# A change to a kernel

A Trainium2 kernel in raw Bass. Each change is traced through the code before it is run; then its result is given, and at the end why.

## The inputs

From the reference program:

~~~python
D_MODEL = 1024
BATCH = 1
SEQ = 512
DEPTH = 2
CHUNK = 64
Q_BLOCK = 128
EPS = 1e-6
GDN_WIDTH = D_MODEL // 2
GDN_HEAD_DIM = 128
GDN_HEADS = GDN_WIDTH // GDN_HEAD_DIM
CONV_K = 4
FOX_WIDTH = D_MODEL - GDN_WIDTH
FOX_HEAD_DIM = 64
FOX_HEADS = FOX_WIDTH // FOX_HEAD_DIM
MEM_TOKENS = 256
MEM_HEADS = 4
MEM_HEAD_DIM = D_MODEL // MEM_HEADS
PEER_HEADS = 8
PEER_KEYS = 128
PEER_EXPERTS = PEER_KEYS * PEER_KEYS
PEER_QDIM = 256
PEER_HALF = PEER_QDIM // 2
PEER_TOPK = 16
PEER_TOKEN_BLOCK = 128
IN_COLS = 3 * GDN_WIDTH + GDN_WIDTH + 2 * GDN_HEADS + 3 * FOX_WIDTH + FOX_HEADS
kernel_name = "hybrid_gdn_fox_peer_trunk"
_drawn_inputs = setup_inputs
def setup_inputs(seed: int = 0) -> dict:
    key = jax.random.key(seed)
    ks = jax.random.split(key, 26)
    nrm = jax.random.normal
    D = D_MODEL
    def gain(k, n):
        return 1.0 + 0.02 * nrm(k, (DEPTH, n), jnp.float32)
    dt = jnp.exp(jax.random.uniform(ks[5], (DEPTH, GDN_HEADS), jnp.float32,
                                    minval=np.log(1e-3), maxval=np.log(1e-1)))
    return {
        "x": nrm(ks[0], (BATCH, SEQ, D), jnp.float32),
        "mem": nrm(ks[1], (BATCH, MEM_TOKENS, D), jnp.float32),
        "mix_norm": gain(ks[2], D),
        "w_in": nrm(ks[3], (DEPTH, D, IN_COLS), jnp.float32) * D ** -0.5,
        "conv_w": nrm(ks[4], (DEPTH, CONV_K, 1, 3 * GDN_WIDTH), jnp.float32) * CONV_K ** -0.5,
        "a_log": jnp.log(jax.random.uniform(ks[6], (DEPTH, GDN_HEADS), jnp.float32, minval=1.0, maxval=16.0)),
        "dt_bias": dt + jnp.log(-jnp.expm1(-dt)),
        "gdn_out_norm": gain(ks[7], GDN_HEAD_DIM),
        "fox_q_norm": gain(ks[8], FOX_HEAD_DIM),
        "fox_k_norm": gain(ks[9], FOX_HEAD_DIM),
        "fox_f_bias": 2.0 + 0.5 * nrm(ks[10], (DEPTH, FOX_HEADS), jnp.float32),
        "w_out": nrm(ks[11], (DEPTH, D, D), jnp.float32) * D ** -0.5,
        "xattn_norm": gain(ks[12], D),
        "mem_norm": gain(ks[13], D),
        "w_mq": nrm(ks[14], (DEPTH, D, D), jnp.float32) * D ** -0.5,
        "w_mkv": nrm(ks[15], (DEPTH, D, 2 * D), jnp.float32) * D ** -0.5,
        "mq_norm": gain(ks[16], MEM_HEAD_DIM),
        "mk_norm": gain(ks[17], MEM_HEAD_DIM),
        "w_mo": nrm(ks[18], (DEPTH, D, D), jnp.float32) * D ** -0.5,
        "ffn_norm": gain(ks[19], D),
        "w_pq": nrm(ks[20], (DEPTH, D, PEER_HEADS * PEER_QDIM), jnp.float32) * D ** -0.5,
        "sub_keys": nrm(ks[21], (DEPTH, 2, PEER_HEADS, PEER_KEYS, PEER_HALF), jnp.float32) * PEER_HALF ** -0.5,
        "expert_u": nrm(ks[22], (DEPTH, PEER_EXPERTS, D), jnp.float32) * D ** -0.5,
        "expert_v": nrm(ks[23], (DEPTH, PEER_EXPERTS, D), jnp.float32) * PEER_HEADS ** -0.5,
    }
def setup_inputs(seed=0):
    import zlib
    import numpy as np
    out = dict(_drawn_inputs(seed))
    spreads = {}
    factors = {'xattn_norm': 3.627, 'mem_norm': 3.042, 'mq_norm': 3.55, 'mk_norm': 3.547}
    for name, (base, spread) in spreads.items():
        noise = np.random.default_rng([zlib.crc32(name.encode()), seed]).standard_normal(out[name].shape)
        drawn = base * np.exp(spread * noise) if base else spread * noise
        out[name] = __import__('jax').numpy.asarray(drawn.astype(out[name].dtype))
    for name, factor in factors.items():
        out[name] = (out[name] * factor).astype(out[name].dtype)
    return out
~~~

## The kernel

This version passes the check below. Parts that the changes do not touch are left out, as marked.

~~~python
import concourse.bass as bass
import numpy as np
from concourse import mybir
from contextlib import ExitStack
P = 128
D = 1024
SEQ = 512
DEPTH = 2
NT = SEQ // P
DC = D // P
CH = 64
GH = 4
# ... lines 13 to 17 left out
PH = 8
TOPK = 16
CONV_K = 4
NEXP_HI = 128
EPS = 1e-6
N_PAIRS = 11
PAIR_VS, PAIR_OUT, PAIR_MQ, PAIR_MK, PAIR_MV, PAIR_MO, PAIR_PQ = 3, 4, 5, 6, 7, 8, 9
WCHUNKS = 4
NEG = -1e30
# ... lines 27 to 34 stand in the diff
PC = {}
_at = 0
for _name, _n in (("mix", DC), ("xattn", DC), ("mem", DC), ("ffn", DC), ("conv", 12 * CONV_K), ("gdn_out", 1),
                  ("fox_q", 1), ("fox_k", 1), ("mq", 2), ("mk", 2), ("dt", GH), ("a_log", GH), ("f_bias", FH)):
    PC[_name] = _at
    _at += _n
# ... lines 41 to 43 left out
CC = {}
_at = 0
for _name, _n in (("ident", P), ("ones", P), ("tri_chunk", P), ("tri", P), ("strict", P),
                  ("level", LEVELS * P), ("causal", P), ("iota", P), ("row", 2 * NROW - 1), ("row2", 2 * NROW - 2), ("bias", 6)):
# ... lines 48 to 50 left out
def constants():
# ... lines 52 to 57 left out
    put("ident", np.eye(P))
# ... lines 59 to 65 left out
    put("iota", np.broadcast_to(b, (P, P)))
# ... lines 67 to 69 left out
    put("bias", np.broadcast_to(np.array([EPS, 0.0, 0.0, 0.0, 0.0, 0.0]), (P, 6)))
    put_rows = c[0:NROW, CC["bias"]:]
    put_rows[:, 1] = [1.0] * 8 + [1.0 / FD] * 16
    put_rows[:, 2] = [np.log(P ** -0.5)] * 4 + [0.0] * 4 + [np.log(FD ** -0.5)] * 8 + [0.0] * 8
    return c
def trunk_kernel(nc, x, mem, weights, params, consts, keys, expert_u, expert_v, out):
# ... lines 76 to 82 stand in the diff
    with ctx:
        def sb(name, shape, dt=f32):
            return ctx.enter_context(nc.sbuf_tensor(name, shape, dt))
        def sem(name):
            return ctx.enter_context(nc.semaphore(name))
        X = sb("X", [P, NT, D])
# ... lines 89 to 93 left out
        sb("arena", [P, ARENA])
        par = sb("par", [P, NPAR])
        cst = sb("cst", [P, NCONST])
        stats = sb("stats", [P, 256])
        PS = ctx.enter_context(nc.psum_tensor("PS", [P, 8, 512], f32))
        ident = cst[:, CC["ident"]:CC["ident"] + P]
# ... lines 100 to 104 left out
        iota = cst[:, CC["iota"]:CC["iota"] + P]
# ... lines 106 to 118 left out
        def area(name, offset, *dims, dt=f32):
            n = int(np.prod(dims))
            assert offset + n <= ARENA, (name, offset, dims)
            return nc.alloc_sbuf_tensor_at(name, [P, *dims], dt, offset=base + 4 * offset)[:]
        def area_r(name, offset, *dims):
            return area(name, offset, *dims, dt=f32r)
        def along(v, n):
            a = v.shape[1]
            return v.rearrange("p (a o) -> p a o", o=1).to_broadcast([P, a, n])
# ... lines 128 to 174 left out
        nmax = sb("nmax", [P, 32])
        rsum = sb("rsum", [P, 32])
        rinv = sb("rinv", [P, 32])
        crow_all = area("crow_all", 2 * 1024, FH, SEQ)
        fq_hi, fq_lo, fk_hi = (area_r(name, 24 * RW + i * 4 * SEQ, 4, SEQ) for i, name in enumerate(("fq_hi", "fq_lo", "fk_hi")))
        fk_lo = area_r("fk_lo", 24 * RW + 12 * SEQ + NT * 512, 4, SEQ)
        memx = area("memx", 0, MT, D)
        memT = area("memT", 2048, DC, MEM)
        mem_hi, mem_lo = area_r("mem_hi", 16384, DC, MEM), area_r("mem_lo", 2048, DC, MEM)
        qx = area("qx", 4096, DC, SEQ)
        kx = area("kx", 8192, DC, MEM)
        vx = area("vx", 10240, MT, D)
        xtmp = area("xtmp", 12288, 8, 512)
        h_hi, h_lo = area_r("h_hi", 0, DC, SEQ), area_r("h_lo", 4096, DC, SEQ)
# ... lines 189 to 191 left out
        hot_own = area("hot", 8192, 2, 2, HOT * P)
        def hot(t, s):
            return hot_own[:, s] if s < 2 else scores[:, t, (s - 2) * 2 * HOT * P:(s - 1) * 2 * HOT * P].rearrange("p (k n) -> p k n", k=2)
        u_raw = area("u_raw", 10240, 2, DC * P)
        u_hi, u_lo = area_r("u_hi", 12288, 2, DC * P), area_r("u_lo", 14336, 2, DC * P)
        act_ring = area("act_ring", 16384, 2, SEQ)
        picked = area("picked", 17408, 3, P)
        digitf = area("digitf", 17792, 2, P)
        digits = area("digits", 18048, 2, P, dt=u32)
        gstage = area("gstage", 26624, NEXP_HI, P)
        rest = area("rest", 43008, 4, P)
# ... lines 203 to 220 stand in the diff
        w_free = [sem("w_free0"), sem("w_free1")]
        layer_left, cleared, layer_entered = sem("layer_left"), sem("cleared"), sem("layer_entered")
        local = []
        def lsem(name):
            s = sem(name)
            local.append(s)
            return s
        stage_done = lsem("stage_done")
        rstd_ready, hn_ready, transposed, gained = lsem("rstd_ready"), lsem("hn_ready"), lsem("transposed"), lsem("gained")
        pad_zeroed, proj_done, raw_stored, conv_done = lsem("pad_zeroed"), lsem("proj_done"), lsem("raw_stored"), lsem("conv_done")
        softarg, softexp, gate_cols = lsem("softarg"), lsem("softexp"), lsem("gate_cols")
        sq_ready, ss_done, rs_ready, normed = lsem("sq_ready"), lsem("ss_done"), lsem("rs_ready"), lsem("normed")
        cums_done, cums_stored, cols_ready = lsem("cums_done"), lsem("cums_stored"), lsem("cols_ready")
        gb_done, gb_stored = lsem("gb_done"), lsem("gb_stored")
        kq_done, kq_used, diff_ready, decay_ready, mask_ready = (lsem("kq_done"), lsem("kq_used"), lsem("diff_ready"),
                                                                 lsem("decay_ready"), lsem("mask_ready"))
        eg_ready, qd_ready = lsem("eg_ready"), lsem("qd_ready")
        lev_ready, p_done, p_stored = lsem("lev_ready"), lsem("p_done"), lsem("p_stored")
        inv_done, inv_stored = lsem("inv_done"), lsem("inv_stored")
        uw_done = lsem("uw_done")
        ws_done, vnew_ready = lsem("ws_done"), lsem("vnew_ready")
        chunk_done, state_ready, o_stored = lsem("chunk_done"), lsem("state_ready"), lsem("o_stored")
        att_done, max_ready, exp_ready, prob_ready = lsem("att_done"), lsem("max_ready"), lsem("exp_ready"), lsem("prob_ready")
        pt_done, pt_stored, pv_done, o_ready = lsem("pt_done"), lsem("pt_stored"), lsem("pv_done"), lsem("o_ready")
        ot_done, ot_stored = lsem("ot_done"), lsem("ot_stored")
        crow_saved, crow_loaded = lsem("crow_saved"), lsem("crow_loaded")
        fqk_hi_ready = lsem("fqk_hi_ready")
        gemm_done = lsem("gemm_done")
        xg_done, xg_stored = lsem("xg_done"), lsem("xg_stored")
        sc_done, sc_stored = lsem("sc_done"), lsem("sc_stored")
        gate_diff, gate_exp, picks_ready, pickT_done, pickT_stored = (lsem("gate_diff"), lsem("gate_exp"), lsem("picks_ready"),
                                                                      lsem("pickT_done"), lsem("pickT_stored"))
        x_hi_ready, x_lo_ready = lsem("x_hi_ready"), lsem("x_lo_ready")
# ... lines 254 to 259 stand in the diff
        v_loaded = [lsem(f"v_loaded{r}") for r in range(QUAD)]
        gate_loaded = [lsem("gate_loaded0"), lsem("gate_loaded1")]
        saved_loaded = [lsem("saved_loaded0"), lsem("saved_loaded1")]
        uhi_ready, ulo_ready, vhi_ready, vlo_ready = lsem("uhi_ready"), lsem("ulo_ready"), lsem("vhi_ready"), lsem("vlo_ready")
        act_done, gelu_done, wt_ready, whi_ready, wlo_ready = (lsem("act_done"), lsem("gelu_done"), lsem("wt_ready"),
                                                               lsem("whi_ready"), lsem("wlo_ready"))
        tile_used, y_done = lsem("tile_used"), lsem("y_done")
# ... lines 267 to 279 left out
        def _(sp):
            sp.dma_start(X[:], x.rearrange("(t p) d -> p t d", p=P)).then_inc(x_loaded, 16)
            with nc.sync.Fori(0, DEPTH) as l:
                w_layer = weights[bass.ds(l, 1)].rearrange("l q s p n -> (l q) s p n")
                with nc.sync.Fori(0, N_PAIRS) as q:
                    for s in range(2):
                        sp.wait_ge(w_free[s], l * N_PAIRS + q + 1)
                        sp.dma_start(wring[:, s].rearrange("p c n -> p (c n)"),
                                     w_layer[bass.ds(q, 1), s].rearrange("q p n -> (q p) n")).then_inc(w_loaded[s], 16)
                u_layer = expert_u[bass.ds(l, 1)].rearrange("l i p n -> (l i) p n")
                v_layer = expert_v[bass.ds(l, 1)].rearrange("l (i p) n -> p (l i) n", p=P)
                def load_u(n, slot):
                    sp.wait_ge(uhi_ready, n + 1)
                    sp.wait_ge(ulo_ready, n + 1)
                    sp.dma_start(u_raw[:, slot], u_layer[bass.ds(n, 1)].rearrange("i p n -> (i p) n")).then_inc(u_loaded[slot], 16)
                sp.wait_ge(stage_done, 4 * (S_NORM3 + 1))
                with nc.sync.Fori(0, NEXP_HI // 2) as j:
                    for slot in range(2):
                        load_u(j * 2 + slot, slot)
# ... lines 299 to 310 stand in the diff
                for r in range(QUAD):
                    load_v(r, r)
                sp.wait_ge(stage_done, 4 * (S_PICK + 1))
                for slot in range(2):
                    sp.wait_ge(act_saved[slot], 16 * NEXP_HI // 2)
                def load_pair(g, ks):
                    for k in ks:
                        half, r = k // QUAD, k % QUAD
                        if r == 0:
                            sp.wait_ge(wt_ready, g * PAIR + (k + 4))
                            load_gated(g * 2 + half, half)
                        sp.wait_ge(vhi_ready, g * PAIR + (k + 1))
                        sp.wait_ge(vlo_ready, g * PAIR + (k + 1))
                        load_v(g * PAIR + k, r)
                load_pair(0, range(QUAD, PAIR))
                with nc.sync.Fori(1, NEXP_HI // PAIR) as g:
                    load_pair(g, range(PAIR))
                sp.wait_ge(stage_done, 4 * (S_PEER + 1))
                layer_end(sp, l)
            sp.dma_start(out.rearrange("(t p) d -> p t d", p=P), X[:]).then_inc(out_stored, 16)
            sp.wait_ge(out_stored, 16)
        @block.tensor
        def _(pe):
            mm = nc.tensor.matmul
# ... lines 335 to 378 left out
            def row_sums(base, lhsTs, squares):
                for i, lhsT in enumerate(lhsTs):
                    pe.wait_ge(sq_ready, base + i + 1)
                    mm(PS[0:NROW, 0, :], lhsT, squares[:, (base + i) % 2, :], start=i == 0, stop=i == len(lhsTs) - 1).then_inc(ss_done, 1)
# ... lines 383 to 393 left out
            with nc.tensor.Fori(0, DEPTH) as l:
                pe.sem_inc(act_done, 2)
                pe.sem_inc(spread_done, 4)
                pe.sem_inc(w_used, WCHUNKS)
                pe.sem_inc(tile_used, QUAD)
# ... lines 399 to 428 left out
                for h in range(GH):
# ... lines 430 to 432 left out
                    mm(PS[:, bank, :], sel(h, GH), row_T[0:GH, :], start=True, stop=True).then_inc(gb_done, 1)
# ... lines 434 to 586 left out
                for i in range(MH):
                    pe.wait_ge(normed, 20 + i + 1)
                    mm(PS[:, 2 + i % 4, 0:MEM], sel(i, NROW), xtmp[0:NROW, 5, 0:MEM], start=True, stop=True).then_inc(bc_done, 1)
# ... lines 590 to 634 left out
                for t in range(NT):
                    if t >= 2:
                        pe.wait_ge(sc_stored, t - 1)
                    for k in range(16):
                        last = mm(PS[:, 4 * (t % 2) + k // 4, (k % 4) * P:(k % 4 + 1) * P], qp[:, k, t * P:(t + 1) * P], keys_sb[:, k, :],
# ... lines 640 to 642 left out
                def expert_acts(n, slot):
                    pe.wait_ge(uhi_ready, n + 3)
                    pe.wait_ge(ulo_ready, n + 3)
                    pe.wait_ge(gelu_done, n + 1)
                    for c in range(DC):
                        cs = slice(c * P, (c + 1) * P)
                        last = parts_product(PS[:, slot, :], u_hi[:, slot, cs], u_lo[:, slot, cs], h_hi[:, c, :], h_lo[:, c, :],
# ... lines 650 to 668 stand in the diff
                                pe.wait_ge(hot_ready, step + 1)
# ... lines 670 to 676 stand in the diff
                    r = k % QUAD
                    pe.wait_ge(vhi_ready, g * PAIR + (k + 1 + QUAD))
# ... lines 679 to 685 stand in the diff
                        if final:
                            last.then_inc(y_done, 1)
                    if not final:
                        last.then_inc(tile_used, 1)
                n_pairs = NEXP_HI // PAIR
                for k in range(PAIR):
                    expert_values(0, k, k == 0, False)
                with nc.tensor.Fori(1, n_pairs - 1) as g:
                    for k in range(PAIR):
                        expert_values(g, k, False, False)
                for k in range(PAIR):
                    expert_values(n_pairs - 1, k, False, k == PAIR - 1)
# ... lines 698 to 700 left out
        def _(act):
# ... lines 702 to 706 left out
            def rstd(base, tiles):
                cols = slice(base, base + tiles)
                fn(rstd_col[:, cols], ss_col[:, cols], ACT.Ln, bias=eps_col, scale=1.0 / D)
                act.drain()
                fn(rstd_col[:, cols], rstd_col[:, cols], ACT.Exp, bias=zero_col, scale=-0.5).then_inc(rstd_ready, tiles)
# ... lines 712 to 733 left out
            with nc.scalar.Fori(0, DEPTH) as l:
                act.dma_start(par[:], params[bass.ds(l, 1)].rearrange("l p n -> (l p) n")).then_inc(par_loaded, 16)
# ... lines 736 to 739 left out
                act.sem_inc(vhi_ready, QUAD)
# ... lines 741 to 745 left out
                with nc.scalar.Fori(0, PAIR_VS) as q:
                    for s in range(2):
                        split_w(l, q, s, LATE)
                        split_w(l, q + s, 1 - s, EARLY)
                        for m in range(4):
                            b = s * 4 + m
                            act.wait_ge(proj_done, q * 8 + (b + 1))
                            fn(raw[:, bass.ds(q * 8 + b, 1), 3:RW].rearrange("p o n -> p (o n)"), PS[:, b, :], ACT.Copy).then_inc(raw_stored, 1)
# ... lines 754 to 799 left out
                for h in range(GH):
                    if h >= 2:
                        act.wait_ge(qd_ready, h - 1)
                    fn(tmp[:, 6 + h % 2, :], gb[:, h, :], ACT.Exp).then_inc(eg_ready, 1)
# ... lines 804 to 928 left out
                def gelu_saved(n, half_n, slot, first=False):
                    if not first:
                        act.wait_ge(act_saved[slot], half_n * 16)
                    gelu(n, slot)
                    act.wait_ge(gelu_done, n + 3)
                    act.dma_start(acts_dram[bass.ds(n, 1)].rearrange("i p n -> (i p) n"), act_ring[:, slot]).then_inc(act_saved[slot], 16)
                def acts_step(j, slot, first=False, final=False):
                    if not final:
                        split_u(j * 2 + (slot + 2), j + 1, slot)
                    gelu_saved(j * 2 + slot, j, slot, first)
                def gates_store(t, i):
                    n = NEXP_HI // GATE_CHUNKS
                    act.dma_start(gates_dram[t, :, bass.ds(i * n, n), :].rearrange("j i t -> j (i t)"),
                                  gstage[:, bass.ds(i * n, n), :].rearrange("j i t -> j (i t)")).then_inc(gates_out, 16)
                split_u(0, 0, 0)
                split_u(1, 0, 1)
                for t in range(NT):
# ... lines 946 to 966 stand in the diff
                    fn(pickT[:, 0:3, :].rearrange("p k n -> p (k n)"), PS[:, 4, 0:3 * P], ACT.Copy).then_inc(pickT_stored, 1)
                    acts_step(pairs - 1 + j0, 1)
                    if t:
                        act.wait_ge(gates_out, 16 * GATE_CHUNKS * t)
                    def spread_pair(j, final=False):
                        for slot in range(2):
                            acts_step(j + (j0 + pairs), slot, final=final)
                            for m in range(HOTS_PER_U):
                                ring = slot * HOTS_PER_U + m
                                step = j * (2 * HOTS_PER_U) + ring
# ... lines 977 to 983 stand in the diff
                        spread_pair(U_SPREAD // 2 - 1, final=True)
                    act.wait_ge(spread_stored, 2 + (t + 1) * HOTS)
                stage_end(act, l, S_PICK)
                with nc.scalar.Fori(0, NEXP_HI // PAIR) as g:
                    def split_v(k):
                        act.wait_ge(v_loaded[k % QUAD], g * 32 + 16 * (k // QUAD) + 16)
                        act.wait_ge(tile_used, g * PAIR + (k + 1))
                        fn(v_hi[:, k % QUAD, :], v_raw[:, k % QUAD, :], ACT.Copy).then_inc(vhi_ready, 1)
                    def split_gated(k):
                        act.wait_ge(wt_ready, g * PAIR + (k + 9))
                        act.wait_ge(tile_used, g * PAIR + (k + 1))
                        fn(g_hi[:, k % QUAD, :], wt_ring[:, k % 2, :], ACT.Copy).then_inc(whi_ready, 1)
                    for k in range(PAIR):
# ... lines 997 to 1001 left out
        def _(dve):
            v = nc.vector
            def norm(base, src, tiles, gain, dst):
                def evacuate(t):
                    k = base + t
                    dve.wait_ge(transposed, k + 1)
                    for half in range(2):
                        last = v.tensor_tensor(dst[:, 4 * half:4 * half + 4, t * P:(t + 1) * P], heads(2 * (k % 2) + half),
                                               along(par[:, PC[gain] + 4 * half:PC[gain] + 4 * half + 4], P), ALU.mult)
                    last.then_inc(gained, 1)
                for t in range(tiles):
# ... lines 1013 to 1016 left out
                    v.tensor_scalar(hn[:, k % 2, :], src[:, t, :], rstd_col[:, k:k + 1], None, ALU.mult).then_inc(hn_ready, 1)
# ... lines 1018 to 1020 left out
            def add_residual(base):
                for s in range(2):
                    for t in range(NT):
                        dve.wait_ge(gemm_done, base + s * NT + t + 1)
                        xs = X[:, t, s * 512:(s + 1) * 512]
                        v.tensor_tensor(xs, PS[:, s * NT + t, :], xs, ALU.add)
            def norm_items(base, items, apply, buf, between=None):
                for i, item in enumerate(items):
                    if i >= 2:
                        dve.wait_ge(ss_done, base + i - 1)
                    v.tensor_tensor(buf[:, (base + i) % 2, :], item, item, ALU.mult).then_inc(sq_ready, 1)
                if between is not None:
                    between()
                for i in range(len(items)):
                    dve.wait_ge(bc_done, base + i + 1)
                    apply(i, PS[:, 2 + i % 4, :])
            def split_x(x0, dst, src, hi, step=1):
                for i in range(DC // step):
                    cs = slice(i * step, (i + 1) * step)
# ... lines 1040 to 1045 stand in the diff
                dve.sem_inc(wt_ready, PAIR)
                dve.sem_inc(vlo_ready, QUAD)
                dve.sem_inc(wlo_ready, 2)
                norm(0, X, NT, "mix", hT)
                stage_end(dve, l, S_NORM1)
                split_x(XP_MIX, x_lo, hT, x_hi)
                dve.wait_ge(pad_zeroed, 1)
                with v.Fori(0, 12) as m:
                    dve.wait_ge(raw_stored, m + 9)
                    row = raw[:, bass.ds(m, 1), :].rearrange("p o n -> p (o n)")
                    dst = conv[:, bass.ds(m, 1), :].rearrange("p o n -> p (o n)")
                    def tap(j):
                        return par[:, bass.ds(m * CONV_K + PC["conv"] + j, 1)]
                    v.tensor_scalar(dst, row[:, 0:SEQ], tap(0), None, ALU.mult)
                    for j in range(1, CONV_K):
                        dve.drain()
                        last = v.scalar_tensor_tensor(dst, row[:, j:j + SEQ], tap(j), dst, ALU.mult, ALU.add)
# ... lines 1063 to 1066 left out
                v.tensor_tensor(small[:, :, 0:4], small[:, :, 0:4], dtb, ALU.add)
                v.tensor_tensor(small[:, :, 8:16], small[:, :, 8:16], fbb, ALU.add)
                dve.drain()
                v.tensor_scalar(small[:, :, 8:16], small[:, :, 8:16], -1.0, None, ALU.mult)
                dve.drain()
                v.scalar_tensor_tensor(soft[:, :, 0:4], small[:, :, 0:4], -1.0, small[:, :, 0:4], ALU.mult, ALU.max)
                v.scalar_tensor_tensor(soft[:, :, 8:16], small[:, :, 8:16], -1.0, small[:, :, 8:16], ALU.mult, ALU.max)
# ... lines 1074 to 1090 left out
                def apply_qk(i, rs):
                    x_i = qk_items[i]
                    if i < 8:
                        v.tensor_tensor(x_i, x_i, rs, ALU.mult).then_inc(normed, 1)
                    else:
                        v.scalar_tensor_tensor(x_i, x_i, pcol("fox_q" if i < 12 else "fox_k"), rs, ALU.mult, ALU.mult).then_inc(normed, 1)
# ... lines 1097 to 1147 left out
                for n in range(SEQ // CH):
# ... lines 1149 to 1151 left out
                    v.tensor_tensor(v_new[rows, n % 2, :], u_tok[rows, t, :], PS[rows, n % 2, :], ALU.subtract).then_inc(vnew_ready, 1)
# ... lines 1153 to 1161 left out
                def apply_o(i, rs):
                    v.scalar_tensor_tensor(yT[:, i, :], o_T[:, i, :], pcol("gdn_out"), rs, ALU.mult, ALU.mult)
                    dve.drain()
                    v.tensor_tensor(yT[:, i, :], yT[:, i, :], raw[:, 12 + i, 3:RW], ALU.mult).then_inc(normed, 1)
# ... lines 1166 to 1172 left out
                def fox_close(t):
# ... lines 1174 to 1178 left out
                    v.tensor_tensor(tmp[:, 4 + t % 2, :].rearrange("p (h n) -> p h n", n=FD),
                                    PS[:, 4 + t % 2, :].rearrange("p (h n) -> p h n", n=FD),
                                    along(rinv[:, t * FH:(t + 1) * FH], FD), ALU.mult).then_inc(o_ready, 1)
                dve.wait_ge(crow_loaded, 16)
                for i in range(NT * FH):
# ... lines 1184 to 1194 left out
                    v.tensor_reduce(nmax[:, i:i + 1], s_i[:, 0:n], AX.X, ALU.max, negate=True).then_inc(max_ready, 1)
# ... lines 1196 to 1209 left out
                def x_square(i):
# ... lines 1211 to 1215 left out
                    v.tensor_tensor(xtmp[:, 2 * (k % 2):2 * (k % 2) + 2, 0:n], src, src, ALU.mult).then_inc(sq_ready, 1)
# ... lines 1217 to 1227 left out
                def mem_normalise(i):
# ... lines 1229 to 1232 left out
                    v.tensor_scalar(p_i, p_i, rinv[:, i:i + 1], None, ALU.mult).then_inc(prob_ready, 1)
                for i in range(NT * MH):
# ... lines 1235 to 1237 left out
                    v.tensor_scalar(nmax[:, i:i + 1], nmax[:, i:i + 1], (2 * P) ** -0.5, None, ALU.mult).then_inc(max_ready, 1)
# ... lines 1239 to 1245 left out
                norm(2 * NT + MT, X, NT, "ffn", hT)
# ... lines 1247 to 1258 left out
                for t in range(NT):
# ... lines 1260 to 1263 left out
                    for h in range(PH):
                        v.tensor_tensor(cand.rearrange("p (a b) -> p a b", b=TOPK), along(top[:, 2 * h, :], TOPK),
                                        over(top[:, 2 * h + 1, :], TOPK), ALU.add)
                        dve.drain()
                        top16(cand, cand2, best[:, h, :], besti[:, h, :])
                    dve.drain()
# ... lines 1270 to 1277 stand in the diff
                    v.tensor_copy(digitf[:], digits[:])
                    dve.drain()
                    for side in range(2):
                        side_hot = scores[:, t, :].rearrange("p (k a) -> p k a", a=TOPK)
                        v.tensor_tensor(side_hot, along(digitf[:, side, :], TOPK), over(iota[:, 0:TOPK], P), ALU.is_equal)
                        dve.drain()
                        for h in range(PH):
                            v.tensor_tensor(side_hot[:, h * TOPK:(h + 1) * TOPK, :], side_hot[:, h * TOPK:(h + 1) * TOPK, :],
                                            over(topf[:, 2 * h + side, :], TOPK), ALU.mult)
                        dve.drain()
                        v.tensor_reduce(picked[:, side, :], side_hot, AX.X, ALU.add)
                        dve.drain()
                    dve.wait_ge(gate_exp, t + 1)
                    gate = picked[:, 2, :].rearrange("p (h k) -> p h k", k=TOPK)
                    v.tensor_reduce(rsum[:, 0:PH], gate, AX.X, ALU.add)
# ... lines 1293 to 1304 stand in the diff
                                v.tensor_scalar(hot(t, k)[:, 0, es], iota, hi_key, gate_col, ALU.is_equal, ALU.mult)
# ... lines 1306 to 1311 stand in the diff
                        if r == 0:
                            dve.wait_ge(gate_loaded[half], g * 16 + 16)
# ... lines 1314 to 1324 stand in the diff
                        v.tensor_tensor(g_lo[:, k % QUAD, :], wt_ring[:, k % 2, :], g_hi[:, k % QUAD, :].bitcast(f32), ALU.subtract).then_inc(wlo_ready, 1)
# ... lines 1326 to 1340 stand in the diff
        def _(pool):
            g = nc.gpsimd
            pool.wait_ge(const_loaded, 16)
            def split_w(q, s, cols=512):
                for c in range(DC):
                    pool.wait_ge(w_hi_ready, q * (2 * DC) + (s * DC + c + 1))
                    g.tensor_tensor(w_lo[:, c % WCHUNKS, 0:cols], wring[:, s, c, 0:cols], w_hi[:, c % WCHUNKS, 0:cols].bitcast(f32),
                                    ALU.subtract).then_inc(w_lo_ready, 1)
# ... lines 1349 to 1351 left out
            with g.Fori(0, DEPTH) as l:
# ... lines 1353 to 1355 left out
                with g.Fori(0, PAIR_VS) as q:
# ... lines 1357 to 1363 left out
                for t in range(NT):
# ... lines 1365 to 1367 left out
                    g.tensor_tensor(grid(5), over(strict, GH), along(beta[:, cols], P), ALU.mult)
# ... lines 1369 to 1375 left out
                for h in range(GH):
                    pool.wait_ge(eg_ready, h + 1)
                    g.tensor_tensor(qd[:, h, :], conv[:, h, :], tmp[:, 6 + h % 2, :], ALU.mult).then_inc(qd_ready, 1)
                stage_end(pool, l, S_KQ)
                for k in range(4 * LEVELS):
# ... lines 1381 to 1386 left out
                    g.tensor_tensor(tmp[:, k % 2, :].rearrange("p (h n) -> p h n", n=P),
                                    A[:, t, :].rearrange("p (h n) -> p h n", n=P), over(level(k // 4), GH), ALU.mult).then_inc(lev_ready, 1)
# ... lines 1389 to 1392 left out
                for k, pairs in ((S_OUT1, [PAIR_OUT]), (S_NORM2, []), (S_XPROJ, [PAIR_MQ, PAIR_MK, PAIR_MV]), (S_XNORM, []), (S_XATT, []),
                                 (S_OUT2, [PAIR_MO]), (S_NORM3, [])):
                    for q in pairs:
# ... lines 1396 to 1398 left out
                pool.dma_start(keys_sb.rearrange("p k n -> p (k n)"), keys[bass.ds(l, 1)].rearrange("l p n -> (l p) n")).then_inc(keys_loaded, 16)
# ... lines 1400 to 1402 left out
                def split_u(n, slot):
                    pool.wait_ge(uhi_ready, n + 3)
                    g.tensor_tensor(u_lo[:, slot, :], u_raw[:, slot, :], u_hi[:, slot, :].bitcast(f32), ALU.subtract).then_inc(ulo_ready, 1)
                for slot in range(2):
                    split_u(slot, slot)
                stage_end(pool, l, S_PQ)
                with g.Fori(1, NEXP_HI // 2) as j:
# ... lines 1410 to 1415 stand in the diff
                for s in local:
                    pool.sem_clear(s)
                pool.sem_inc(cleared, 1)
def kernel(**inputs):
    import numpy as _np
# ... lines 1421 to 1428 left out
    for l in range(DEPTH):
        w = a["w_in"][l]
        small = _np.zeros((D, 512), w.dtype)
# ... lines 1432 to 1460 left out
~~~

## The check

Each version is built for the chip and then run in the instruction-level simulator with its race detector on. The run must end, and the outputs must be finite and agree with the reference within bounds. A version can fail by a data race, a semaphore race, a deadlock, NaN or inf, wrong values, a read of memory that it has not written, or a refusal by the build. The simulator fills memory that was never written with NaN and refuses most reads of bytes that still belong to an earlier tile.

## Change 1, to the kernel above

~~~diff
--- before.py
+++ after.py
@@ -27,8 +27,12 @@
 HOT = 4
 HOTS = P // HOT
 GATE_CHUNKS = 4
-U_PER_T = NEXP_HI // NT
 U_SPREAD = 16
+U_PICK = 20
+U_FIRST = NEXP_HI - (NT - 1) * (U_PICK + U_SPREAD)
+NG = NT - 1
+GATHERS = 4
+N_SLOTS = P
 HOTS_PER_U = HOTS // U_SPREAD
 QUAD = 4
 PAIR = 2 * QUAD
@@ -76,7 +80,7 @@
     f32, u32 = mybir.dt.float32, mybir.dt.uint32
     ALU, ACT, AX = mybir.AluOpType, mybir.ActivationFunctionType, mybir.AxisListType
     f32r = mybir.dt.float32r
-    gates_dram = nc.dram_tensor("gates_dram", (NT - 1, P, NEXP_HI, P), f32, kind="Internal").ap()
+    gates_dram = nc.dram_tensor("gates_dram", (NG - 1, P, NEXP_HI, P), f32, kind="Internal").ap()
     crow_dram = nc.dram_tensor("crow_dram", (FH, SEQ), f32, kind="Internal").ap()
     acts_dram = nc.dram_tensor("acts_dram", (NEXP_HI, P, SEQ), f32, kind="Internal").ap()
     ctx = ExitStack()
@@ -203,18 +207,26 @@
         cand = area("cand", 43520, 2 * P)
         cand2 = area("cand2", 43776, 2 * P)
         v_hi, v_lo = area_r("v_hi", 0, QUAD, D), area_r("v_lo", 4096, QUAD, D)
-        g_hi, g_lo = area_r("g_hi", 8192, QUAD, SEQ), area_r("g_lo", 10240, QUAD, SEQ)
-        wt_ring = area("wt_ring", 12288, 2, SEQ)
+        g_hi, g_lo = area_r("g_hi", 8192, QUAD, NG * P), area_r("g_lo", 9728, QUAD, NG * P)
+        wt_ring = area("wt_ring", 11264, 2, NG * P)
         v_raw = area("v_raw", 18432, QUAD, D)
-        saved_ring = [area("saved0", 22528, QUAD, SEQ), area("saved1", 13312, QUAD, SEQ)]
-        gate_ring = [area("gates0", 43008, NT - 1, QUAD * P), area("gates1", 15360, NT - 1, QUAD * P)]
+        saved_ring = [area("saved0", 22528, QUAD, NG * P), area("saved1", 12032, QUAD, NG * P)]
+        gate_ring = [area("gates0", 43008, NG - 1, QUAD * P), area("gates1", 13568, NG - 1, QUAD * P)]
+        v_rows = [area(f"v_row{r}", at, D) for r, at in enumerate((14592, 15616, 16640, 24576))]
+        act0 = area("act0", 24064, N_SLOTS)
+        w0 = area("w0", 24192, N_SLOTS)
         top = sb("top", [P, 16, TOPK])
         topi = sb("topi", [P, 16, TOPK], u32)
         topf = sb("topf", [P, 16, TOPK])
         best = sb("best", [P, PH, TOPK])
         besti = sb("besti", [P, PH, TOPK], u32)
         pickT = sb("pickT", [P, 3, P])
-        print("REMAIN", nc.sbuf_bytes_remaining)
+        gate0 = sb("gate0", [P, N_SLOTS])
+        row_index = sb("row_index", [P, N_SLOTS], u32)
+        places = sb("places", [P, 2])
+        own_place, layer_rows = places[:, 0:1], places[:, 1:2]
+        act_index = area("act_index", 24320, N_SLOTS, dt=u32)
+        place_f = area("place_f", 24448, N_SLOTS)
         x_loaded, const_loaded, out_stored = sem("x_loaded"), sem("const_loaded"), sem("out_stored")
         par_loaded, mem_loaded, keys_loaded = sem("par_loaded"), sem("mem_loaded"), sem("keys_loaded")
         w_loaded = [sem("w_loaded0"), sem("w_loaded1")]
@@ -254,6 +266,9 @@
         w_hi_ready, w_lo_ready, w_used = lsem("w_hi_ready"), lsem("w_lo_ready"), lsem("w_used")
         hot_ready, spread_done, spread_stored = lsem("hot_ready"), lsem("spread_done"), lsem("spread_stored")
         bc_done = lsem("bc_done")
+        index_ready, macs_done = lsem("index_ready"), lsem("macs_done")
+        act_gathered = [sem("act_gathered0"), sem("act_gathered1")]
+        row_gathered = [sem(f"row_gathered{r}") for r in range(GATHERS)]
         gates_out = lsem("gates_out")
         act_saved = [lsem("act_saved0"), lsem("act_saved1")]
         u_loaded = [lsem("u_loaded0"), lsem("u_loaded1")]
@@ -299,12 +314,12 @@
                 gates_by_row = gates_dram.rearrange("t p i c -> p t (i c)")
                 def load_gated(quad, half):
                     sp.dma_start(gate_ring[half], gates_by_row[:, :, bass.ds(quad * (QUAD * P), QUAD * P)]).then_inc(gate_loaded[half], 16)
-                    sp.dma_start(saved_ring[half], acts_dram[bass.ds(quad * QUAD, QUAD)].rearrange("i p n -> p i n")).then_inc(saved_loaded[half], 16)
+                    sp.dma_start(saved_ring[half], acts_dram[bass.ds(quad * QUAD, QUAD), :, P:SEQ].rearrange("i p n -> p i n")).then_inc(saved_loaded[half], 16)
                 def load_v(n, r):
                     sp.dma_start(v_raw[:, r], v_layer[:, bass.ds(n, 1), :].rearrange("p o n -> p (o n)")).then_inc(v_loaded[r], 16)
-                sp.wait_ge(picks_ready, NT)
-                sp.wait_ge(spread_done, 4 + (NT - 1) * HOTS)
-                sp.wait_ge(gates_out, 16 * GATE_CHUNKS * (NT - 1))
+                sp.wait_ge(picks_ready, NG)
+                sp.wait_ge(spread_done, 4 + (NG - 1) * HOTS)
+                sp.wait_ge(gates_out, 16 * GATE_CHUNKS * (NG - 1))
                 for slot in range(2):
                     sp.wait_ge(act_saved[slot], 16 * QUAD // 2)
                 load_gated(0, 0)
@@ -650,19 +665,23 @@
                                              c == 0, c == DC - 1)
                     last.then_inc(act_done, 1)
                 pe.wait_ge(sc_stored, NT - 1)
-                for t in range(NT):
-                    with nc.tensor.Fori(0, (U_PER_T - U_SPREAD) // 2 - 1) as j:
+                with nc.tensor.Fori(0, U_FIRST // 2) as j:
+                    for slot in range(2):
+                        expert_acts(j * 2 + slot, slot)
+                for t in range(NG):
+                    u0 = U_FIRST + t * (U_PICK + U_SPREAD)
+                    with nc.tensor.Fori(0, U_PICK // 2 - 1) as j:
                         for slot in range(2):
-                            expert_acts(j * 2 + (t * U_PER_T + slot), slot)
-                    expert_acts((t + 1) * U_PER_T - U_SPREAD - 2, 0)
+                            expert_acts(j * 2 + (u0 + slot), slot)
+                    expert_acts(u0 + U_PICK - 2, 0)
                     pe.wait_ge(picks_ready, t + 1)
                     for k in range(3):
                         last = nc.tensor.transpose(PS[:, 4, k * P:(k + 1) * P], picked[:, k, :], ident)
                     last.then_inc(pickT_done, 1)
-                    expert_acts((t + 1) * U_PER_T - U_SPREAD - 1, 1)
+                    expert_acts(u0 + U_PICK - 1, 1)
                     with nc.tensor.Fori(0, U_SPREAD // 2) as j:
                         for slot in range(2):
-                            expert_acts(j * 2 + ((t + 1) * U_PER_T - U_SPREAD + slot), slot)
+                            expert_acts(j * 2 + (u0 + U_PICK + slot), slot)
                             for m in range(HOTS_PER_U):
                                 ring = slot * HOTS_PER_U + m
                                 step = j * (2 * HOTS_PER_U) + (t * HOTS + ring)
@@ -670,7 +689,7 @@
                                 pe.wait_ge(spread_stored, step + 1)
                                 for e in range(HOT):
                                     es = slice(e * P, (e + 1) * P)
-                                    last = mm(PS[:, 5 + ring % 2, es], hot(t, ring % 4)[:, 1, es], hot(t, ring % 4)[:, 0, es], start=True, stop=True)
+                                    last = mm(PS[:, 5 + ring % 2, es], hot(t + 1, ring % 4)[:, 1, es], hot(t + 1, ring % 4)[:, 0, es], start=True, stop=True)
                                 last.then_inc(spread_done, 1)
                 stage_end(pe, l, S_PICK)
                 def expert_values(g, k, first, final):
@@ -679,7 +698,7 @@
                     pe.wait_ge(whi_ready, g * PAIR + (k + 1))
                     pe.wait_ge(vlo_ready, g * PAIR + (k + 1 + QUAD))
                     pe.wait_ge(wlo_ready, g * PAIR + (k + 3))
-                    for i in range(2 * NT):
+                    for i in range(2 * NG):
                         t, half = i // 2, i % 2
                         ts, hs = slice(t * P, (t + 1) * P), slice(half * 512, (half + 1) * 512)
                         last = parts_product(PS[:, i, :], g_hi[:, r, ts], g_lo[:, r, ts], v_hi[:, r, hs], v_lo[:, r, hs], first, final)
@@ -946,21 +965,27 @@
                     act.wait_ge(sc_done, t + 1)
                     fn(scores[:, t, :], PS[:, 4 * (t % 2):4 * (t % 2) + 4, :].rearrange("p b n -> p (b n)"), ACT.Copy).then_inc(sc_stored, 1)
                 stage_end(act, l, S_PQ)
-                for t in range(NT):
-                    j0 = t * U_PER_T // 2
-                    pairs = (U_PER_T - U_SPREAD) // 2
-                    if t == 0:
-                        for slot in range(2):
-                            acts_step(0, slot, first=True)
-                    else:
+                for slot in range(2):
+                    acts_step(0, slot, first=True)
+                with nc.scalar.Fori(1, U_FIRST // 2 - 1) as j:
+                    for slot in range(2):
+                        acts_step(j, slot)
+                act.wait_ge(gate_diff, 1)
+                fn(picked[:, 2, :], picked[:, 2, :], ACT.Exp).then_inc(gate_exp, 1)
+                for slot in range(2):
+                    acts_step(U_FIRST // 2 - 1, slot)
+                for t in range(NG):
+                    j0 = (U_FIRST + t * (U_PICK + U_SPREAD)) // 2
+                    pairs = U_PICK // 2
+                    if t:
                         with nc.scalar.Fori(0, GATE_CHUNKS) as j:
                             gates_store(t - 1, j)
                             for slot in range(2):
                                 acts_step(j + j0, slot)
-                    with nc.scalar.Fori(GATE_CHUNKS if t else 1, pairs - 1) as j:
+                    with nc.scalar.Fori(GATE_CHUNKS if t else 0, pairs - 1) as j:
                         for slot in range(2):
                             acts_step(j + j0, slot)
-                    act.wait_ge(gate_diff, t + 1)
+                    act.wait_ge(gate_diff, t + 2)
                     fn(picked[:, 2, :], picked[:, 2, :], ACT.Exp).then_inc(gate_exp, 1)
                     acts_step(pairs - 1 + j0, 0)
                     act.wait_ge(pickT_done, t + 1)
@@ -977,7 +1002,7 @@
                                 act.wait_ge(spread_done, step + (t * HOTS + 5))
                                 fn(gstage[:, :, bass.ds(step * HOT, HOT)],
                                    PS[:, 5 + ring % 2, :].rearrange("p (e i) -> p i e", i=P), ACT.Copy).then_inc(spread_stored, 1)
-                    last_pair = t == NT - 1
+                    last_pair = t == NG - 1
                     with nc.scalar.Fori(0, U_SPREAD // 2 - last_pair) as j:
                         spread_pair(j)
                     if last_pair:
@@ -1040,6 +1065,11 @@
                     dve.wait_ge(x_hi_ready, x0 + i + 1)
                     v.tensor_tensor(dst[:, cs, :], src[:, cs, :], hi[:, cs, :].bitcast(f32), ALU.subtract).then_inc(x_lo_ready, 1)
             dve.wait_ge(const_loaded, 16)
+            v.tensor_tensor(gate0[:], ident, iota, ALU.mult)
+            v.memset(layer_rows, 0.0)
+            dve.drain()
+            v.tensor_reduce(own_place, gate0[:], AX.X, ALU.add)
+            dve.drain()
             dve.wait_ge(x_loaded, 16)
             with nc.vector.Fori(0, DEPTH) as l:
                 dve.wait_ge(par_loaded, l * 16 + 16)
@@ -1270,8 +1300,8 @@
                     flat = besti[:].rearrange("p h k -> p (h k)")
                     v.tensor_scalar(digits[:, 0, :], flat, 4, None, ALU.logical_shift_right)
                     v.tensor_scalar(digits[:, 1, :], flat, 15, None, ALU.bitwise_and)
-                    if t:
-                        dve.wait_ge(pickT_done, t)
+                    if t >= 2:
+                        dve.wait_ge(pickT_done, t - 1)
                     v.tensor_tensor(picked[:, 2, :].rearrange("p (h k) -> p h k", k=TOPK), best[:],
                                     best[:, :, 0:1].to_broadcast([P, PH, TOPK]), ALU.subtract)
                     dve.drain().then_inc(gate_diff, 1)
@@ -1293,12 +1323,19 @@
                     dve.drain()
                     v.reciprocal(rinv[:, 0:PH], rsum[:, 0:PH])
                     dve.drain()
+                    if t == 0:
+                        v.tensor_tensor(gate0.rearrange("p (h k) -> p h k", k=TOPK), gate, along(rinv[:, 0:PH], TOPK), ALU.mult)
+                        v.scalar_tensor_tensor(digitf[:, 0, :], picked[:, 0, :], float(P), picked[:, 1, :], ALU.mult, ALU.add)
+                        dve.drain()
+                        v.tensor_scalar(row_index[:], digitf[:, 0, :], layer_rows, None, ALU.add)
+                        dve.drain().then_inc(index_ready, 1)
+                        continue
                     v.tensor_tensor(gate, gate, along(rinv[:, 0:PH], TOPK), ALU.mult)
                     dve.drain().then_inc(picks_ready, 1)
-                    dve.wait_ge(pickT_stored, t + 1)
+                    dve.wait_ge(pickT_stored, t)
                     with v.Fori(0, HOTS // 4) as j:
                         for k in range(4):
-                            dve.wait_ge(spread_done, j * 4 + (t * HOTS + k + 1))
+                            dve.wait_ge(spread_done, j * 4 + ((t - 1) * HOTS + k + 1))
                             for e in range(HOT):
                                 es = slice(e * P, (e + 1) * P)
                                 hi_key, lo_key, gate_col = (pickT[:, r, bass.ds(j * (4 * HOT) + k * HOT + e, 1)] for r in range(3))
@@ -1306,6 +1343,12 @@
                                 last = v.tensor_scalar(hot(t, k)[:, 1, es], iota, lo_key, None, ALU.is_equal)
                             last.then_inc(hot_ready, 1)
                 stage_end(dve, l, S_PICK)
+                v.tensor_copy(place_f[:], row_index[:])
+                dve.drain()
+                v.tensor_scalar(place_f[:], place_f[:], layer_rows, float(SEQ), ALU.subtract, ALU.mult)
+                dve.drain()
+                v.tensor_scalar(act_index[:], place_f[:], own_place, None, ALU.add)
+                dve.drain().then_inc(index_ready, 1)
                 with v.Fori(0, NEXP_HI // PAIR) as g:
                     def gated_acts(k):
                         half, r = k // QUAD, k % QUAD
@@ -1314,11 +1357,11 @@
                             dve.wait_ge(saved_loaded[half], g * 16 + 16)
                         dve.wait_ge(wlo_ready, g * PAIR + (k + 1))
                         wt, saved = wt_ring[:, k % 2, :], saved_ring[half][:, r, :]
-                        last = (NT - 1) * P
+                        last = (NG - 1) * P
                         v.tensor_tensor(wt[:, 0:last].rearrange("p (t c) -> p t c", c=P),
                                         saved[:, 0:last].rearrange("p (t c) -> p t c", c=P),
                                         gate_ring[half][:, :, r * P:(r + 1) * P], ALU.mult)
-                        v.tensor_tensor(wt[:, last:SEQ], saved[:, last:SEQ],
+                        v.tensor_tensor(wt[:, last:NG * P], saved[:, last:NG * P],
                                         gstage[:, bass.ds(g * PAIR + k, 1), :].rearrange("p o c -> p (o c)"), ALU.mult).then_inc(wt_ready, 1)
                     def low_part(k):
                         dve.wait_ge(whi_ready, g * PAIR + (k + 1))
@@ -1326,15 +1369,29 @@
                     def low_values(k):
                         dve.wait_ge(vhi_ready, g * PAIR + (k + 1 + QUAD))
                         v.tensor_tensor(v_lo[:, k % QUAD, :], v_raw[:, k % QUAD, :], v_hi[:, k % QUAD, :].bitcast(f32), ALU.subtract).then_inc(vlo_ready, 1)
+                    def gathered_value(k):
+                        r = k % GATHERS
+                        dve.drain()
+                        dve.wait_ge(row_gathered[r], l * (16 * N_SLOTS // GATHERS) + g * (16 * PAIR // GATHERS) + 16 * (k // GATHERS + 1))
+                        v.scalar_tensor_tensor(X[:, 0, :], v_rows[r][:], w0[:, bass.ds(g * PAIR + k, 1)], X[:, 0, :],
+                                               ALU.mult, ALU.add).then_inc(macs_done, 1)
+                    def gathered_weights(half):
+                        slots = bass.ds(g * PAIR + half * PAIR // 2, PAIR // 2)
+                        dve.wait_ge(act_gathered[half], l * (16 * N_SLOTS // 2) + g * (16 * PAIR // 2) + 16 * PAIR // 2)
+                        v.tensor_tensor(w0[:, slots], act0[:, slots], gate0[:, slots], ALU.mult)
                     for k in range(PAIR):
                         gated_acts(k)
                         low_values(k)
                         low_part(k)
-                for i in range(2 * NT):
-                    t, half = i // 2, i % 2
+                        if k % (PAIR // 2) == 0:
+                            gathered_weights(k // (PAIR // 2))
+                        gathered_value(k)
+                for i in range(2 * NG):
+                    t, half = i // 2 + 1, i % 2
                     dve.wait_ge(y_done, i + 1)
                     xs = X[:, t, half * 512:(half + 1) * 512]
                     v.tensor_tensor(xs, PS[:, i, :], xs, ALU.add)
+                v.tensor_scalar(layer_rows, layer_rows, float(NEXP_HI * P), None, ALU.add)
                 stage_end(dve, l, S_PEER)
                 layer_end(dve, l)
         @block.gpsimd
@@ -1410,6 +1467,25 @@
                     for slot in range(2):
                         split_u(j * 2 + slot, slot)
                 stage_end(pool, l, S_PICK)
+                def gather_acts(half_group):
+                    for k in range(half_group * (PAIR // 2), (half_group + 1) * (PAIR // 2)):
+                        g.indirect_dma_start(act0[:, k:k + 1], None, acts_by_place,
+                                             bass.IndirectOffsetOnAxis(act_index[:, k:k + 1], 0)).then_inc(act_gathered[half_group % 2], 16)
+                def gather_row(k):
+                    if k >= GATHERS:
+                        pool.wait_ge(macs_done, k - GATHERS + 1)
+                    g.indirect_dma_start(v_rows[k % GATHERS][:], None, value_rows,
+                                         bass.IndirectOffsetOnAxis(row_index[:, k:k + 1], 0)).then_inc(row_gathered[k % GATHERS], 16)
+                value_rows = expert_v.rearrange("l e d -> (l e) d")
+                acts_by_place = acts_dram.rearrange("i p (n o) -> (i p n) o", o=1)
+                for slot in range(2):
+                    pool.wait_ge(act_saved[slot], 16 * NEXP_HI // 2)
+                pool.wait_ge(index_ready, 2)
+                gather_acts(0)
+                for k in range(N_SLOTS):
+                    gather_row(k)
+                    if k % (PAIR // 2) == 0 and k + PAIR // 2 < N_SLOTS:
+                        gather_acts(k // (PAIR // 2) + 1)
                 stage_end(pool, l, S_PEER)
                 pool.wait_ge(layer_left, 4 * l + 4)
                 pool.sem_inc(layer_entered, 1)
~~~

### Trace

1. Hunks in order.
   - Constants: `U_FIRST = 128 - 3*(20+16) = 20`, `NG = 3`, `GATHERS = 4`, `N_SLOTS = 128`.
   - `gates_dram` shrinks to 2 tiles.
   - Arena map: g_hi, g_lo, wt_ring, saved and gate rings shrink; v_rows, act0, w0, act_index, place_f are added; gate0, row_index, places are new sb tensors.
   - Semaphores: local index_ready and macs_done; persistent act_gathered[2] and row_gathered[4].
   - SP: the early-load waits and the saved slice `P:SEQ`.
   - PE: 20 leading acts, then three tiles, `hot(t + 1, …)`, and 6 value banks.
   - ACT: the same regrouping.
   - DVE: own_place and layer_rows, the t == 0 branch, shifted counts, act_index, the gathered MACs.
   - Pool: the indirect gathers.

2. Do the act counts cover 128 tiles? PE runs `Fori(0, 10)` for 0..19. For t=0, u0=20: Fori(0,9) gives 20..37, then 38, 39, then 8*2 acts 40..55. u0 becomes 56, then 92; the last is 92+20+15 = 127. ACT: pairs 0, 1..8, 9; t=0: 10..18, then 19, then 20..27; t=1 starts at 28 (0..3 with the gate stores, 4..8, 9); t=2 starts at 46, spreads 56..63, the last one `final`. Both engines agree.

3. Can the pick handshake hang? DVE t=0 raises gate_diff to 1; ACT meets it before pair 9 and raises gate_exp to 1. DVE t=1 rewrites picked[:,2], gate_diff 2, and ACT's t=0 trip waits `t + 2` = 2. PE waits picks_ready 1, raised by DVE t=1. DVE t=1 then waits `pickT_stored, t` = 1, which ACT gives after pickT_done 1. DVE t=2 waits `pickT_done, t - 1` = 1 before overwriting picked; t=3 waits 2. At t=1 no wait exists, but the only other user was ACT's exp, closed by gate_exp 1, and PE has transposed nothing yet. No cycle.

4. Spread ring. DVE waits `(t - 1)*HOTS + j*4 + k + 1`; with the initial credit of 4, step 0 passes at 1 and step 4 needs 5, meaning the step-0 matmul is done. For t=3 the last wait is 64+28+3+1 = 96 of a final 100. hot_ready reaches 96, and PE's last wait is 7*4+(64+3)+1 = 96. PE's `hot(t + 1, …)` names the slot DVE wrote as `hot(t, k)` with t=1..3.

5. Early SP loads: picks_ready 3 means every pick is done, so cand, cand2 and rest, under gates0 (43008..44032), are idle. spread_done 4+64 means the spreads of tiles 1 and 2 are done. gates_out 128 matches two stores of four chunks. `scores` has no printed address; saved0 shrank inside its former range (22528..24064), so the early load reaches nothing new.

6. Arena ends: g_hi 8192..9728, g_lo ..11264, wt_ring ..12032, saved1 ..13568, gates1 ..14592, v_row0 ..15616, v_row1 ..16640, v_row2 ..17664; saved0 ..24064, act0 ..24192, w0 ..24320, act_index ..24448, place_f ..24576, v_row3 ..25600, gstage from 26624. Nothing in this stage overlaps. Does v_row1/v_row2 strike act_ring (16384..17408), still being stored by DMA? Pool waits `act_saved[slot]` at 1024, and each slot has 64 saves of 16. That covers it. v_row2 also covers part of picked (17408..17792), whose readers end before S_PICK. The stage_end body is left out; the passing code relies on it for v_hi over h_hi.

7. Gate layout: saved columns P:SEQ are tiles 1..3. gates_dram 0 and 1 hold tiles 1 and 2 (`gates_store(t - 1)` at t=1,2), gstage holds tile 3. wt[:,0:256] uses the DRAM gates, wt[:,256:384] gstage. PE bank i=2*t+half covers 0..5; DVE adds bank i into X tile i//2+1. Six y_done increments match six waits.

8. Indices. ident*iota summed along the row gives p in partition p, with a drain between. `row_index = hi*128 + lo + layer_rows`; layer 1 reaches at most 32767 of 32768 rows. act index: (row - layer_rows)*512 + p, at most 16383*512+127 = 8388223, below 2^24, so exact by the Trainium skill's VectorE page. acts_dram is (i p n), so expert*512 + token is the right element for tile 0, where token = p. layer_rows is raised only after both uses. Each fresh result has a drain before its next use. The mixed pointer and immediate scalars are fp32, within the scalar-operand rule.

9. Who writes gate0? At startup it is scratch; at t=0 it gets gate * rinv before `continue`, after reciprocal and drain. row_index is read by Pool only after index_ready 2; layer 1 rewrites it after S_PEER. Indirect indices are u32 in SBUF, written before that count.

10. row_gathered by hand. k=0..3 issue freely. k=4 waits macs_done 1, so v_row0 has been consumed. DVE waits l*512 + g*32 + 16*(k//4+1): g=0,k=0: 16; k=4: 32; g=15,k=7: 480+32 = 512, which is 32 gathers of 16. Layer 1 begins at 528, consistent with semaphores outside `local`. Only one DMA per semaphore is in flight, because the next waits for the MAC that consumed the last.

11. act_gathered: four DMAs share a semaphore. The DMA page warns that a partial count says nothing of individual transfers; DVE waits for the whole 64. Could group 2 add to semaphore 0 before that wait ends? Group 2 is issued at k=4 after macs_done 1; MAC 0 follows gathered_weights(0), which waited for 64. Middle: group 16 at k=60 follows macs_done 57, i.e. MAC 56, after group 14's wait. Last: group 31 at k=120. The totals 1024 per half per layer match the formula.

12. MAC chain: each `gathered_value` opens with a drain, so X[:,0,:] and w0 are visible. Could Pool and DVE lock? MAC 0 needs row 0 and group 0, issued unconditionally; MAC k frees row k+4. Other DVE waits depend on SP, ACT and PE, none of which wait for macs_done. No cycle. Duplicate experts merely sum, and gathers may repeat a source.

13. Space: the sb tensors grow by 258 words per partition, about 1 KiB; the total cannot be formed, since ARENA is left out. `gate0.rearrange` is called on the tensor itself, not `gate0[:]`; documented use shows rearrange on a tensor, so nothing printed refuses it. Semaphores grow by 8.

14. Weighing: no printed line yields a failure. The riskiest new access is the row gather into v_row0..2 over former u_lo, act_ring and picked bytes, closed by `pool.wait_ge(act_saved[slot], 16 * NEXP_HI // 2)` with stage S_PICK, and on reuse by `pool.wait_ge(macs_done, k - GATHERS + 1)`. The remaining doubt is the builder: unseen space and the handle rearrange. A pass is expected.

Verdict before the run: it passes the check (chance of passing: 77 in 100).

### Result

The version passed the check. It also gave the right result on a Trainium2 chip.

## Why change 1 passed

A near version deadlocked:

~~~text
DeadlockException: Deadlock detected!
simulate(): machine quiescent with 5 timeline(s) still parked — deadlock:
  The program has branches, so an instruction said to be still to come may never run.
  Core 0: PL is stuck at I-11593 (DMACopy, kernel.py:1477): it waits for descriptor-ring space: Sem187 is 448 and must be >= 1472.
  Core 0: DVE is stuck at I-12456 (FusedRegOps, just before kernel.py:1376): row_gathered1 (Sem189) is 208 and must be >= 224. PL I-11231 (DMACopy, kernel.py:1477) adds 16 on each pass of its loop, and PL is stuck in that loop at I-11593; 31 more instructions would add to it.
[cut]
~~~

From that version to this one:

~~~diff
--- before.py
+++ after.py
@@ -268,6 +268,6 @@
         bc_done = lsem("bc_done")
         index_ready, macs_done = lsem("index_ready"), lsem("macs_done")
-        act_gathered = [lsem("act_gathered0"), lsem("act_gathered1")]
-        row_gathered = [lsem(f"row_gathered{r}") for r in range(GATHERS)]
+        act_gathered = [sem("act_gathered0"), sem("act_gathered1")]
+        row_gathered = [sem(f"row_gathered{r}") for r in range(GATHERS)]
         gates_out = lsem("gates_out")
         act_saved = [lsem("act_saved0"), lsem("act_saved1")]
@@ -1373,10 +1373,10 @@
                         r = k % GATHERS
                         dve.drain()
-                        dve.wait_ge(row_gathered[r], g * (16 * PAIR // GATHERS) + 16 * (k // GATHERS + 1))
+                        dve.wait_ge(row_gathered[r], l * (16 * N_SLOTS // GATHERS) + g * (16 * PAIR // GATHERS) + 16 * (k // GATHERS + 1))
                         v.scalar_tensor_tensor(X[:, 0, :], v_rows[r][:], w0[:, bass.ds(g * PAIR + k, 1)], X[:, 0, :],
                                                ALU.mult, ALU.add).then_inc(macs_done, 1)
                     def gathered_weights(half):
                         slots = bass.ds(g * PAIR + half * PAIR // 2, PAIR // 2)
-                        dve.wait_ge(act_gathered[half], g * (16 * PAIR // 2) + 16 * PAIR // 2)
+                        dve.wait_ge(act_gathered[half], l * (16 * N_SLOTS // 2) + g * (16 * PAIR // 2) + 16 * PAIR // 2)
                         v.tensor_tensor(w0[:, slots], act0[:, slots], gate0[:, slots], ALU.mult)
                     for k in range(PAIR):
~~~

The fragile place is the life of the gather semaphores across layers. At each layer's end Pool runs `for s in local: pool.sem_clear(s)`. The passing version declares `act_gathered` and `row_gathered` with `sem(...)`, outside `local`, so their counts run on, and DVE adds `l * (16 * N_SLOTS // 2)` and `l * (16 * N_SLOTS // GATHERS)` to its waits.

The near version used `lsem` and waits without `l`. Its own DVE waits were consistent with the clear. The failing wait is one the source does not print: Pool's indirect DMA waits for descriptor-ring space, with "Sem187 is 448 and must be >= 1472".

`row_gathered1` is Sem189, so by declaration order Sem187 is likely `act_gathered1`. One layer gives it 16 groups of four DMAs, 1024. Then 1472 = 1024 + 448: the ring wait counts through both layers while the semaphore restarted at 0. Seven groups in layer 1 give 448. Row 53, the 14th on `row_gathered1`, is then never issued; DVE holds 208 and needs 224.

The rule, that ring-space waits use uncleared totals, comes from the message together with this arithmetic. The near version on the chip: not run.

The trace in hindsight. The forecast was right. Steps 10 and 11 decided it: recounted, `row_gathered` ends a layer at 32 gathers of 16, 512, layer 1 starts at 528, and each `act_gathered` semaphore gains 1024 per layer. Step 10 saw that the semaphores stand outside `local`, but gave no reason why that matters; step 12's search for a lock omitted the descriptor-ring wait. Step 5 rested on the unprinted place of `scores`, step 6 on the left-out `stage_end` body, step 13 on unseen space totals. The pass settles the builder's doubts about space and `gate0.rearrange` and the chip run gave the right result.

To carry over. When a change adds indirect DMAs issued from Pool inside a loop that clears its semaphores on each pass, check whether the DMAs' completion semaphores are among those cleared, because the unprinted descriptor-ring wait may count on from the earlier pass.
